# A change to a kernel

A Trainium2 kernel in raw Bass. Each change is traced through the code before it is run; then its result is given, and at the end why.

## The inputs

From the reference program:

~~~python
D_MODEL = 1024
BATCH = 1
SEQ = 1024
DEPTH = 1
DEC_BATCH = 8
DEC_SEQ = 8
PAST_LEN = 8192
PAGE_SIZE = 128
N_META = 16
H_R = 8
HD_R = 64
C_R = H_R * HD_R
D_W_LORA = 64
D_A_LORA = 64
D_G_LORA = 128
P_R = 3 * C_R + D_W_LORA + D_A_LORA + D_G_LORA
LNX_EPS = 64e-5
H_A = 8
H_KV = 4
HD_A = 64
C_A = H_A * HD_A
C_KV = H_KV * HD_A
H_IDX = 8
D_IDX = 64
TOPK_MAX = 256
P_A = C_A + 2 * C_KV + H_IDX * D_IDX + H_IDX + D_IDX
ROPE_THETA = 500000.0
ROT_FRAC = 4
Q_BLOCK = 128
P_G = 2 * D_MODEL
N_IN = P_R + P_A + P_G
D_FF = ((8 * D_MODEL // 3 + 127) // 128) * 128
CONV_W = 3
RMS_EPS = 1e-6
kernel_name = 'hybrid_rwkv7_dsa_step'
~~~

The reference program's inputs, by name, type and shape:

~~~text
x_prompt: float32 [1, 1024, 1024]
x_sample: float32 [8, 8, 1024]
cache_k: float32 [1, 640, 128, 4, 64]
cache_v: float32 [1, 640, 128, 4, 64]
cache_kidx: float32 [1, 640, 128, 64]
state_rwkv: float32 [1, 8, 8, 64, 64]
state_rwkv_shift: float32 [1, 8, 1792]
state_ffn_conv: float32 [1, 8, 2, 2816]
page_table: int32 [8, 64]
meta_tokens: float32 [16, 1024]
norm1_g: float32 [1, 1024]
w_in: float32 [1, 1024, 5448]
rwkv_mu: float32 [1, 1792]
rwkv_w0: float32 [1, 512]
rwkv_w_w2: float32 [1, 64, 512]
rwkv_a0: float32 [1, 512]
rwkv_w_a2: float32 [1, 64, 512]
rwkv_w_g2: float32 [1, 128, 512]
rwkv_k_k: float32 [1, 512]
rwkv_k_a: float32 [1, 512]
rwkv_r_k: float32 [1, 8, 64]
rwkv_lnx_g: float32 [1, 512]
rwkv_lnx_b: float32 [1, 512]
w_br_rwkv: float32 [1, 512, 1024]
w_br_attn: float32 [1, 512, 1024]
w_out: float32 [1, 1024, 1024]
norm2_g: float32 [1, 1024]
w_up: float32 [1, 1024, 5632]
conv_w: float32 [1, 3, 2816]
conv_b: float32 [1, 2816]
w_down: float32 [1, 2816, 1024]
final_norm_g: float32 [1024]
~~~

## The kernel

This version passes the check below. Parts that the changes do not touch are left out, as marked.

~~~python
import concourse.bass as bass
from concourse import mybir
from contextlib import ExitStack
F32 = mybir.dt.float32
I32 = mybir.dt.int32
U32 = mybir.dt.uint32
ALU = mybir.AluOpType
ACT = mybir.ActivationFunctionType
AX = mybir.AxisListType
D = 1024
KD = D // 128
N_META, SEQ = 16, 1024
TP = N_META + SEQ
# ... lines 14 to 27 left out
def project_attention(nc, I, xT, ident, T, k_out, v_out, ki_out, S):
# ... lines 29 to 31 left out
    with ExitStack() as sc:
        sc.enter_context(nc.cleanup_on_exit())
        W = sc.enter_context(nc.sbuf_tensor("pa_W", [128, 4, KD, NC4], F32))
# ... lines 35 to 46 left out
        PG = sc.enter_context(nc.psum_tensor("pa_PG", [128, 4, 512], F32))
        PT = sc.enter_context(nc.psum_tensor("pa_PT", [128, 12, 128], F32))
        PR = sc.enter_context(nc.psum_tensor("pa_PR", [128, 512], F32))
        written, loaded, w_in, x_in = (
            [nc.alloc_semaphore(name=f"pa_{n}{i}") for i in range(k)]
            for n, k in (("written", 2), ("loaded", 3), ("w_in", 5), ("x_in", 3)))
        (g_in, ident_in, cs_in, gained, summed, rooted, gemm_done, copied, roped, turned, stored, spread,
         levelled) = (
            nc.alloc_semaphore(name=f"pa_{n}")
# ... lines 56 to 230 left out
CH = 64
COLS = [(0, 368), (368, 368), (736, 368)]
def prompt_and_project(nc, I, S, E, T, xT, KX, kx_in, ya_out, ya_dram, PM_dram, shift_out, gates, ident):
# ... lines 234 to 241 left out
    with ExitStack() as sc:
        sc.enter_context(nc.cleanup_on_exit())
        def sb(name, shape, dt=F32):
            return sc.enter_context(nc.sbuf_tensor(f"dp_{name}", shape, dt))
# ... lines 246 to 251 left out
        P = sb("P", [128, 4, TP])
# ... lines 253 to 259 left out
        W = sb("W", [128, 2, KD, 256])
# ... lines 261 to 268 left out
        names = ("small_in", "later_in", "dotted", "rectified", "weighted", "scored", "peaked", "expd", "normed", "tiled",
                 "untiled", "summed", "placed", "zeroed", "padded", "turned",
                 "gathered", "masked", "spread", "early_in", "indexed", "product", "copied", "mixed", "sent", "packed", "same_in",
                 "tallied", "totalled")
        (small_in, later_in, dotted, rectified, weighted, scored, peaked, expd, normed, tiled, untiled, summed, placed,
         zeroed, padded, turned, gathered, masked, spread, early_in, indexed, product, copied, mixed, sent, packed,
         same_in, tallied, totalled) = (nc.alloc_semaphore(name=f"dp_{n}") for n in names)
        w_in, gate_out, pm_out, spilled = (
            [nc.alloc_semaphore(name=f"dp_{n}{i}") for i in range(2)]
# ... lines 278 to 280 left out
        HEADS = [(0, None)] + [(j, h) for j in range(1, NQ) for h in range(8)]
# ... lines 282 to 307 left out
        with nc.Block() as block:
            @block.sync
            def _(sp):
# ... lines 311 to 314 left out
                def sends(u):
# ... lines 316 to 321 left out
                    if j == 2 and t < NT:
                        sp.wait_ge(mixed, t + 1)
                        sp.dma_start(PM_dram[t], PMT[:, t % 2]).then_inc(pm_out[t % 2], 16)
                        if t == NT - 1:
                            sp.dma_start(shift_out, SH[:, :, :]).then_inc(sent, 16)
# ... lines 327 to 334 left out
                sp.dma_start(mu[:, :], I["mu"]).then_inc(small_in, 16)
                sp.dma_start(sh[:, :, :], I["shift"]).then_inc(small_in, 16)
# ... lines 337 to 361 left out
                sp.wait_ge(sent, 16)
# ... lines 363 to 502 left out
            def _(act):
# ... lines 504 to 569 left out
                act.wait_ge(zeroed, 1)
                act.wait_ge(small_in, 32)
# ... lines 572 to 594 left out
            def _(pool):
                for i in range(2):
                    pool.memset(PX[:, i, 0:1], 0.0)
                pool.drain().then_inc(zeroed, 1)
# ... lines 599 to 779 left out
def sample_scores(nc, I, E, low, KX, SCT, kx_in, ya_out, sent, PM_dram, SC, ident):
    NR = 4 * 4
    with ExitStack() as sc:
        sc.enter_context(nc.cleanup_on_exit())
        def sb(name, shape, dt=F32):
            return sc.enter_context(nc.sbuf_tensor(f"ss_{name}", shape, dt))
# ... lines 786 to 794 left out
        PW = sc.enter_context(nc.psum_tensor("ss_PW", [128, 2, 512], F32))
        names = ("woven", "turned", "evacuated", "dotted", "rectified", "weighted", "placed", "ready",
                 "own_dotted", "own_rectified", "own_weighted", "own_placed", "own_sent", "low_in")
        (woven, turned, evacuated, dotted, rectified, weighted, placed, ready,
         own_dotted, own_rectified, own_weighted, own_placed, own_sent,
         low_in) = (nc.alloc_semaphore(name=f"ss_{n}") for n in names)
        with nc.Block() as block:
            @block.sync
            def _(sp):
# ... lines 804 to 813 left out
                for p in range(4):
                    sp.wait_ge(placed, 4 * p + 4)
                    for t in range(4):
                        rows = SCT[32 * t:32 * t + 16, p % 2].rearrange("p r n -> p (r n)")
                        early, late = SC[16 * p:16 * p + 16, :], SC[64 + 16 * p:64 + 16 * p + 16, :]
                        if t < 2:
                            sp.dma_start(early[:, 2048 * t:2048 * t + 2048], rows).then_inc(sent[p % 2], 16)
                        elif t == 2:
                            sp.dma_start(early[:, 4096:HALF], rows[:, 0:HALF - 4096]).then_inc(sent[p % 2], 16)
                            sp.dma_start(late[:, 0:6144 - HALF], rows[:, HALF - 4096:]).then_inc(sent[p % 2], 16)
                        else:
                            sp.dma_start(late[:, 6144 - HALF:PAST - HALF], rows).then_inc(sent[p % 2], 16)
# ... lines 826 to 918 left out
            def _(dve):
# ... lines 920 to 925 left out
                def place(r):
                    dve.wait_ge(weighted, r + 1)
                    if r % 4 == 0 and r >= 8:
                        dve.wait_ge(sent[r // 4 % 2], 80)
                    dve.tensor_copy(SCT[:, r // 4 % 2, r % 4, :], PW[:, r % 2, :]).then_inc(placed, 1)
# ... lines 931 to 938 left out
                dve.tensor_copy(SCQ[:, :], PW[:, 0, 0:QS]).then_inc(own_placed, 1)
# ... lines 940 to 948 left out
def rwkv_factors(nc, I, PM_dram, PM, low, F, PL, pats, pats_in, sc_sent):
# ... lines 950 to 955 left out
    with ExitStack() as sc:
        sc.enter_context(nc.cleanup_on_exit())
        def sb(name, shape, dt=F32):
            return sc.enter_context(nc.sbuf_tensor(f"rf_{name}", shape, dt))
# ... lines 960 to 967 left out
        W0, W1, A0, A1, G0, G1, PC = (
            sc.enter_context(nc.psum_tensor(f"rf_P{i}", [128, 512], F32)) for i in range(7))
        PW, PA, PG = (W0, W1), (A0, A1), (G0, G1)
# ... lines 971 to 974 left out
        (small_in, keep_in, hsum_in, k_in, r_in, v_in, squared, sq_done, bounded, rooted, inverted, w_done, a_done,
         g_done, back_done, bonus_done, w_read, a_read, g_read, summed, mapped, normed, bonused, exps,
         bonus_read) = (nc.alloc_semaphore(name=f"rf_{n}") for n in names)
        at = lambda u: (u // 4, u % 4, slice(PARTS[u // 4][0], sum(PARTS[u // 4])), PARTS[u // 4][1])
        with nc.Block() as block:
            @block.sync
            def _(sp):
# ... lines 982 to 986 left out
                for dst, src in ((hback[:, :, :], I["hback32"]), (g2[:, :], I["w_g2"]), (ones[:, :], I["ones_pair"])):
                    sp.dma_start(dst, src).then_inc(small_in, 16)
# ... lines 989 to 993 left out
            def _(pe):
# ... lines 995 to 1001 left out
                def square_sums():
                    pe.wait_ge(hsum_in, 16)
                    for c in range(4):
                        pe.wait_ge(squared, c + 1)
# ... lines 1006 to 1020 left out
                pe.wait_ge(small_in, 16 * 3)
# ... lines 1022 to 1039 left out
            def _(act):
# ... lines 1041 to 1044 left out
                for u in range(NV):
                    j, c, cols, w = at(u)
                    if u == BEFORE:
                        act.wait_ge(k_in, 16)
                        for e in range(4):
                            act.activation(SQ[:, e], PM[:, 4 + e, :], ACT.Square,
                                           scale=vec[:, 2, e:e + 1]).then_inc(squared, 1)
# ... lines 1052 to 1063 left out
                for u in range(NV):
# ... lines 1065 to 1072 left out
                    act.activation(F["G"][:, c, cols], PG[u % 2][:, 0:w], ACT.Copy).then_inc(g_read, 1)
# ... lines 1074 to 1138 left out
def rwkv_chunks(nc, I, PM, F, PL, pats, pats_in, M, soon, s_out, ss_out, yr_dram, ya_dram, SC_dram, gates, ident):
    with ExitStack() as sc:
        sc.enter_context(nc.cleanup_on_exit())
        def sb(name, shape, dt=F32):
            return sc.enter_context(nc.sbuf_tensor(f"rc_{name}", shape, dt))
# ... lines 1144 to 1151 left out
        US = sb("US", [128, 4, CH])
        ST = sb("ST", [128, 4, CH])
        SS = sb("SS", [128, 4, NSEQ, CH])
# ... lines 1155 to 1164 stand in the diff
                 "ss_in", "mean_done", "centred", "squared", "var_done", "var_read", "deviated", "rooted", "back_done",
                 "gated", "yr_ready")
        (started, padded, gram, g_dve, g_act, w1_done, w1_read, wt_read, u_done, u_read, y_done, y_read,
         s_done, s_read, spread, ss_done, ss_read, ss_new, ss_in, mean_done, centred, squared, var_done, var_read,
         deviated, rooted, back_done, gated, yr_ready) = (nc.alloc_semaphore(name=f"rc_{n}") for n in names)
        yr_out = nc.alloc_semaphore(name="rc_yr_out")
        z_ready, q_done, q_read, z_done = (
            [nc.alloc_semaphore(name=f"rc_{n}{i}") for i in range(2)]
# ... lines 1173 to 1178 left out
        HEADS = (slice(0, 64), slice(64, 128))
        YR = F["B"]
        YC = [(256 * b, 256) for b in range(4)] + [(1024, R - 1024)]
        LASTB = len(YC) - 1
        parts = lambda b: [slice(0, 4)] if b == LASTB else [slice(0, 2), slice(2, 4)]
# ... lines 1184 to 1186 left out
        before = lambda c: sum(levels(x) for x in range(c % 2, c, 2))
# ... lines 1188 to 1200 left out
        with nc.Block() as block:
            @block.sync
            def _(sp):
                sp.dma_start(SS[:, :, :, :], I["state"]).then_inc(ss_in, 16)
                sp.wait_ge(ss_new, 4)
                sp.dma_start(ss_out, SS[:, :, :, :]).then_inc(soon["sent"], 16)
                for b in range(LASTB):
                    c, w = YC[b]
                    if b == 3:
# ... lines 1210 to 1212 left out
                        sp.dma_start(M["YT"][:, 0], yr_dram[:, :, 0:W3]).then_inc(soon["yr_in"], 16)
                        for i in range(2):
                            sp.dma_start(M["WM"][:, i, :], I["wb"][:, i]).then_inc(soon["wm_in"][i], 16)
                            for j in range(2):
                                sp.dma_start(M["G"][:, 2 * i + j, :], gates[KD * j + i][:, 0:W3]
                                             ).then_inc(soon["g_in"][2 * i + j], 16)
                            if i == 0:
                                sp.dma_start(M["YT"][:, 1], ya_dram[:, :, 0:W3]).then_inc(soon["ya_in"], 16)
                        for i in range(2):
                            sp.dma_start(M["XR"][:, i, :], I["xt"][:, i, 0:W3]).then_inc(soon["xr_in"][i], 16)
                        sp.wait_ge(y_done, SHORT)
                        sp.dma_start(M["SC"], SC_dram).then_inc(soon["sc_in"], 16)
                    sp.wait_ge(yr_ready, b + 1)
                    sp.dma_start(yr_dram[:, :, c:c + w], F["G"][:, :, c:c + w]).then_inc(
                        yr_out if b < 2 else soon["sent"], 16)
                sp.wait_ge(s_read, 17)
                sp.dma_start(s_out, ST[:, :, :]).then_inc(soon["sent"], 16)
                c, w = YC[LASTB]
                sp.wait_ge(yr_ready, LASTB + 1)
                sp.dma_start(yr_dram[:, :, c:c + w], F["G"][:, :, c:c + w]).then_inc(soon["sent"], 16)
# ... lines 1233 to 1243 left out
            def _(pe):
# ... lines 1245 to 1250 left out
                def corners(s, at, lhsT, rhs, home):
                    for e in range(2):
                        for b in range(2):
                            p = 2 * b + e
                            for g in range(2):
                                held, out = HEADS[g], HEADS[g ^ b]
# ... lines 1257 to 1263 stand in the diff
                both = lambda c: lambda g, p: read_and_erase(c, g, p)
                def gram_b(n):
# ... lines 1266 to 1385 left out
                def variance(b, P):
                    w = YC[b][1]
                    pe.wait_ge(squared, min(2 * b + 2, 9))
# ... lines 1389 to 1391 left out
                def back(b, h, P):
                    w = YC[b][1]
                    pe.wait_ge(rooted, b + 1)
# ... lines 1395 to 1400 stand in the diff
                    x, n = c + 1, c + 2
                    chain = c >= 0
                    ahead = 0 <= x < NCK and levels(x) > 2
# ... lines 1404 to 1426 left out
                    if c >= 4:
# ... lines 1428 to 1433 left out
                        if stage == 2:
                            back(b, 0, C1)
# ... lines 1436 to 1446 left out
                    if c >= 4:
# ... lines 1448 to 1451 left out
                        if stage == 2:
                            pe.wait_ge(gated, 2 * b + 1)
                            back(b, 1, C1)
# ... lines 1455 to 1464 stand in the diff
                    c, w = YC[b]
                    ps = parts(b)[h]
                    act.wait_ge(centred, 2 * b + h + 1)
                    if b:
                        act.wait_ge(var_done, b)
                    act.activation(SQ[:, ps, 0:w], YR[:, ps, c:c + w], ACT.Square).then_inc(squared, 1)
# ... lines 1471 to 1474 left out
                for c in range(-2, NCK):
# ... lines 1476 to 1500 left out
                        act.wait_ge(gram, 4 * n + 4)
                        act.activation(BK[:, kept(n)], halves(G1), ACT.Copy).then_inc(g_act, 1)
                    if c >= 4 and c % 4 == 0:
# ... lines 1504 to 1509 stand in the diff
                    "p (o n) -> p o n", o=1).to_broadcast([128, 4, 128])
                one = lambda i: masks[:, i:i + 1, :].to_broadcast([128, 4, CH])
# ... lines 1512 to 1525 left out
                def level_q(n, l):
# ... lines 1527 to 1529 left out
                    dve.tensor_tensor(in_banks(Q2[:, s]), square_of(s), mask, ALU.mult)
                    dve.tensor_copy(in_banks(ZT2[:, s]), turned_of(s))
                    dve.drain().then_inc(q_read[s], 1)
                def level_z(n, l):
# ... lines 1534 to 1536 left out
                    dve.tensor_tensor(z, z, square_of(s), ALU.add).then_inc(z_ready[s], 1)
# ... lines 1538 to 1575 left out
                def gate(b, h, P):
                    c, w = YC[b]
                    ps = parts(b)[h]
                    n = ps.stop - ps.start
                    dve.wait_ge(back_done, 2 * b + h + 1)
                    z = in_parts((big, big2)[h][:, :, :].rearrange("p b n -> p (b n)"), n, w)
                    dve.tensor_tensor(z, YR[:, ps, c:c + w], in_parts(P, n, w), ALU.mult)
                    dve.drain().then_inc(gated, 1)
                    for i, p in enumerate(range(4)[ps]):
                        dve.scalar_tensor_tensor(z[:, i], z[:, i], lng[:, p:p + 1], F["RKK"][:, p, c:c + w],
                                                 ALU.mult, ALU.add)
                    dve.drain()
                    dve.tensor_tensor(F["G"][:, ps, c:c + w], z, F["G"][:, ps, c:c + w], ALU.mult)
                    if ps.stop == 4:
                        dve.drain().then_inc(yr_ready, 1)
                dve.wait_ge(pats_in, 16 * 6)
                dve.wait_ge(started, 1)
                for c in range(-2, NCK):
# ... lines 1594 to 1615 left out
                    if c >= 4:
# ... lines 1617 to 1621 left out
                        if stage == 2:
                            gate(b, 0, C1)
# ... lines 1624 to 1633 left out
                    if c >= 4:
# ... lines 1635 to 1638 left out
                            invert(b)
                        if stage == 2:
                            gate(b, 1, C1)
# ... lines 1642 to 1651 stand in the diff
BY_POOL, LISTED, FLIP, F0 = 12, 3, 12, 14
CUTS = ((0, 0), (0, 7), (1, 4))
CHUNKS = ((0, 8), (8, 16), (16, NF))
# ... lines 1655 to 1657 left out
W3 = 368
def merge_tiles(base, arena):
    return {
        "HT": base[:, 0:NF * W3].rearrange("p (f n) -> p f n", f=NF),
# ... lines 1662 to 1667 left out
        "YT": arena[:, 4416:7360].rearrange("p (j k n) -> p j k n", j=2, k=4),
        "G": arena[:, 7360:8832].rearrange("p (i n) -> p i n", i=4),
        "WM": arena[:, 8832:10880].rearrange("p (i n) -> p i n", i=2),
# ... lines 1671 to 1684 left out
def tail(nc, I, S, M, soon, gates, yr_dram, ya_dram, v_out, conv_out, y, ident):
    W = W3
    PW = TP - 2 * W
    HALF_F = NF // 2
    H = W // 2
    with ExitStack() as sc:
        sc.enter_context(nc.cleanup_on_exit())
        def sb(name, shape, dt=F32):
            return sc.enter_context(nc.sbuf_tensor(f"tl_{name}", shape, dt))
        KV, SC, VAL, IDX, YT, G, WM, XR = (M[n] for n in ("KV", "SC", "VAL", "IDX", "YT", "G", "WM", "XR"))
        slot256 = lambda i: M["rest"][0:64, 256 * i:256 * i + 256]
        VB, IB, keep, key, hit0, hit1 = (slot256(i) for i in range(6))
        K2, PG2, H2a, H2b, ROW2 = (M["rest"][:, 1536 + 128 * i:1664 + 128 * i] for i in range(5))
        HT, X1, XN, TQ, C, BC, SQ = (M[n] for n in ("HT", "X1", "XN", "TQ", "C", "BC", "SQ"))
        cst, cw, gains = (M[n] for n in ("cst", "cw", "gains"))
# ... lines 1700 to 1723 left out
        QF, E8 = sb("QF", [128, 2, 2, 128]), sb("E8", [64, 2, 128])
        P = sb("P", [128, 2, NK])
        PTS = sb("PTS", [128, 2, 3, 128])
# ... lines 1727 to 1734 stand in the diff
        WS, TX, HB = (M[n] for n in ("WS", "TX", "HB"))
        part1, part2, part3, part5 = (M["parts"][:, i] for i in range(4))
        AA = T[:, :, :, :].rearrange("p a i n -> p (a i n)")[:, 0:2 * 386].rearrange("p (a n) -> p a n", a=2)
# ... lines 1738 to 1757 stand in the diff
        freed = [nc.alloc_semaphore(name=f"tl_freed{i}") for i in range(3)]
# ... lines 1759 to 1766 stand in the diff
                order += [("branch", g, u) for u in range(16)] + [("out", g, t) for t in range(KD)]
            if 0 < g < 3:
                order += [("rows", g - 1, i) for i in range(6)]
# ... lines 1770 to 1777 left out
        LAST_BANKS = ((K1, PSS, PY), (PSUM_S, BANK_A, BANK_B))
# ... lines 1779 to 1805 left out
        with nc.Block() as block:
            @block.sync
            def _(sp):
                def load_wm(i):
# ... lines 1810 to 1813 left out
                    if q < KD:
                        sp.wait_ge(branched, 16 * ((i - 2) // 16) + 2 * q + 2)
                    else:
                        sp.wait_ge(projected, KD * ((i - 2) // 16) + q - KD + 1)
                    src = I["wb"][:, m] if m < KD else I["wo"][:, m - KD]
                    sp.dma_start(WM[:, i % 2, :], src).then_inc(wm_in[i % 2], 16)
                def load_gate(u):
# ... lines 1821 to 1823 left out
                    sp.wait_ge(merged, u - 3)
                    sp.dma_start(G[:, u % 4, :], gates[KD * (i % 2) + i // 2][:, col(g)]).then_inc(g_in[u % 4], 16)
                def load_x(i):
                    if i < 2:
                        return
                    sp.wait_ge(x1_done, 16 * ((i - 2) // KD) + (i - 2) % KD + 1)
                    sp.dma_start(XR[:, i % 2, :], I["xt"][:, i % KD, col(i // KD)]).then_inc(xr_in[i % 2], 16)
# ... lines 1831 to 1846 left out
                def load_block(n):
                    if n < 2:
                        sp.wait_ge(b_done, 2 * NF - 1 + n)
                    elif n == 2:
                        sp.wait_ge(branched, 48)
# ... lines 1852 to 1857 left out
                for g in range(3):
                    if g == 1:
                        sp.wait_ge(branched, 16)
                    if g == 2:
                        sp.wait_ge(summed, 16)
                    if g:
                        sp.dma_start(YT[:, 0], yr_dram[:, :, col(g)]).then_inc(yr_in, 16)
                        load_wm(16 * g)
                        load_gate(16 * g)
                        w = W if g < 2 else PW
                        sp.dma_start(YT[:, 1, :, 0:w], ya_dram[:, :, W * g:W * g + w]).then_inc(ya_in, 16)
                    else:
                        sp.wait_ge(sent, 16 * 5)
                        sp.dma_start(late[:, :], I["late"]).then_inc(late_in, 16)
                        for dst, src in ((ones[:, :], I["ones_all"]), (gains, I["gains"])):
                            sp.dma_start(dst, src).then_inc(small_in, 16)
# ... lines 1874 to 1878 left out
                    if g == 0:
                        for dst, src in ((pti[0:64, :], I["pt_query"]), (pti[64:128, :], I["pt_query"]),
                                         (own[:, :], I["own"]), (QTS[:, :, :], S["qT"]), (KTS[:, :, :], S["kT"]),
                                         (VN[:, :], v_out[TP:R, :])):
                            sp.dma_start(dst, src).then_inc(list_in, 16)
# ... lines 1884 to 1905 left out
                for b, (r, n) in enumerate(row_blocks):
                    sp.wait_ge(last_read, b + 1)
                    sp.wait_ge(last_scaled, b + 1)
                    sp.dma_start(y[W * 2 + r:W * 2 + r + n, :], LROW[0:n, b, :]).then_inc(last_out, 16)
                for i in range(2):
                    sp.wait_ge(y_out[i], 16 * 6)
                sp.wait_ge(last_out, 16 * 3)
                sp.wait_ge(conv_sent, 16)
            @block.tensor
            def _(pe):
# ... lines 1916 to 1920 left out
                def sum_tile(n, t):
                    pe.wait_ge(squared, KD * n + t + 1)
                    if t == 0 and n:
                        pe.wait_ge(rooted, n)
                    pe.matmul(PSUM_S[:, 0:W], ones[:, :], SQ[:, t % 2, :], start=t == 0,
                              stop=t == KD - 1).then_inc(sq_used, 1)
                def sums(n, first):
# ... lines 1928 to 1931 left out
                    pe.wait_ge(totalled, (LAST - 1) * (n - BY_PE + 1))
                    pe.wait_ge(rooted, n)
                    pe.matmul(PSUM_S[:, 0:W], ones[:, :], TOTAL[:, :], start=True, stop=False).then_inc(sq_used, 1)
# ... lines 1935 to 1941 stand in the diff
                            pe.wait_ge(wm_in[i % 2], 16 * (i // 2 + 1))
                        if t == 0:
                            pe.wait_ge((yr_in, ya_in)[j], 16 * (g + 1))
                            if g == 2 and j == 1:
                                pe.wait_ge(joined, 1)
                        out = take("branch", g, u)
                        for k in range(4):
                            o = 512 * j + 128 * k
                            last = pe.matmul(out[:, 0:W], WM[:, i % 2, o:o + 128], YT[:, j, k, :],
                                             start=k == 0, stop=k == 3)
                        last.then_inc(branched, 1)
                def project(g):
                    for t in range(KD):
                        i = 16 * g + KD + t
                        pe.wait_ge(wm_in[i % 2], 16 * (i // 2 + 1))
                        out = take("out", g, t)
                        for k in range(KD):
                            if t == 0:
                                pe.wait_ge(merged, 16 * g + 2 * k + 2)
                            last = pe.matmul(out[:, 0:W], WM[:, i % 2, 128 * k:128 * k + 128], MT[:, k, :],
                                             start=k == 0, stop=k == KD - 1)
                        last.then_inc(projected, 1)
# ... lines 1964 to 1981 left out
                def last_rows():
                    pe.wait_ge(gained, 6)
# ... lines 1984 to 1987 left out
                    pe.wait_ge(gained, KD)
                    last_turn(6, (0, 1, 2))
                    for b in range(3):
                        last_turn(7, (b,)).then_inc(last_turned, 1)
                    pe.wait_ge(d_taken, 2 * NBL)
                    pe.wait_ge(totalled, (LAST - 1) * 3 + LAST)
                    pe.wait_ge(squared, KD * 6)
# ... lines 1995 to 1997 left out
                    last.then_inc(last_summed, 1)
# ... lines 1999 to 2128 left out
                for g in range(3):
                    branch(g)
                    if g == 0:
                        pe.wait_ge(small_in, 32)
# ... lines 2133 to 2137 left out
                    for f in range(NF):
                        if g == 1 and f == FLIP:
                            pe.wait_ge(rows_done, 1)
                            pe.transpose(PSS[:, 0:128], ROW2, ident[:, :]).then_inc(flipped, 1)
                        for j in range(2):
                            if g == 1 and f >= F0:
                                s = 2 * (f - F0) + j
                                if s == 0:
                                    pe.wait_ge(list_in, 16 * 6)
# ... lines 2147 to 2158 left out
                for n in range(NBL):
                    block3(n)
                    if n == NBL - 3:
# ... lines 2162 to 2165 left out
                        pe.wait_ge(gained, 2)
                        for t in range(2):
                            last_turn(t, range(3))
                    if n == NBL - 2:
                        pe.wait_ge(gained, 4)
                        for t in range(2, 4):
                            last = last_turn(t, range(3))
                        last.then_inc(last_turned, 1)
# ... lines 2174 to 2196 left out
            def _(act):
                def square(i):
# ... lines 2199 to 2205 left out
                    act.wait_ge(x1_done, i + 1)
# ... lines 2207 to 2209 left out
                    act.activation(to, X1[:, t, :], ACT.Square).then_inc(squared, 1)
# ... lines 2211 to 2226 left out
                def read_a(g, f):
# ... lines 2228 to 2247 left out
                    else:
                        q = pa[:, PW:W].rearrange("p (b q) -> p b q", q=QS)
# ... lines 2250 to 2252 left out
                        act.activation(CL[:, f, 0, :], pa[:, PW - 2:PW], ACT.Copy)
# ... lines 2254 to 2268 left out
                def slot(s):
# ... lines 2270 to 2276 left out
                    if s >= 2 and s % 2 == 0 and s < 34:
# ... lines 2278 to 2281 left out
                        act.activation(P[:, h % 2, :], PSS[:, 0:NK], ACT.Exp, bias=st[:, h % 2, 1:2],
                                       scale=HD ** -0.5, accum_out=st[:, h % 2, 2:3])
                        act.drain().then_inc(expd, 1)
                    if s >= 3 and s % 2 == 1 and s < 35:
# ... lines 2286 to 2289 left out
                        act.activation(PTS[:, h % 2, 0:2, :], PY[:, 0:256].rearrange("p (t c) -> p t c", t=2),
                                       ACT.Copy)
                        act.activation(PTS[0:TS, h % 2, 2, :], PY[0:TS, 256:384], ACT.Copy)
# ... lines 2293 to 2317 left out
                    act.activation(CC[:, f % 2, :], CC[:, f % 2, :], ACT.Gelu).then_inc(curved3, 1)
                def open_gate(i):
                    act.wait_ge(g_in[i % 4], 16 * (i // 4 + 1))
# ... lines 2321 to 2327 stand in the diff
                    for t in range(KD):
                        square(16 * g + t)
                    root(2 * g)
# ... lines 2331 to 2371 left out
                act.wait_ge(last_summed, 1)
                act.wait_ge(xn_done, KD * 5)
                act.activation(RS[:, 0:2], SUM3[:, 0:2], ACT.Sqrt, bias=eps[:, 0:1], scale=1.0 / D)
                act.activation(RS[0:112, 2:3], SUM3[0:112, 2:3], ACT.Sqrt, bias=eps[0:112, 0:1],
                               scale=1.0 / D).then_inc(last_rooted, 1)
                act.wait_ge(last_inverted, 1)
                act.wait_ge(last_turned, 1)
                for b, (r, n) in enumerate(row_blocks):
                    act.activation(LROW[0:n, b, 0:512], LAST_BANKS[0][b][0:n, :], ACT.Copy,
                                   scale=RS[0:n, b:b + 1]).then_inc(last_read, 1)
            @block.gpsimd
            def _(pool):
                pool.wait_ge(sent, 16 * 5)
                pool.memset(AL[:, :], 0.0)
                pool.memset(eps[:, :], EPS)
                pool.drain().then_inc(zeroed, 1)
# ... lines 2388 to 2406 left out
                pool.wait_ge(x1_done, 24)
# ... lines 2408 to 2452 left out
            def _(dve):
# ... lines 2454 to 2469 left out
                def branch(g, u):
# ... lines 2471 to 2473 left out
                    dve.wait_ge(g_ready, i + 1)
                    dve.wait_ge(branched, i + 1)
# ... lines 2476 to 2484 left out
                    dve.drain().then_inc(merged, 1)
                def project(g, t):
                    i = KD * g + t
                    dve.wait_ge(xr_in[i % 2], 16 * (i // 2 + 1))
                    dve.wait_ge(projected, i + 1)
                    dve.tensor_tensor(X1[:, t, :], XR[:, i % 2, :], bank("out", g, t)[:, 0:W], ALU.add)
                    dve.drain().then_inc(x1_done, 1)
                    dve.drain().then_inc(freed[use["out", g, t] % 3], 1)
                def add_down(g, t):
                    dve.wait_ge(half_done, 2 * KD * g + 2 * t + 2)
                    dve.tensor_tensor(X1[:, t, :], X1[:, t, :], bank("down", g, t)[:, 0:W], ALU.add)
                    dve.drain().then_inc(x1_done, 1)
                    dve.drain().then_inc(freed[use["down", g, t] % 3], 1)
                def total(n, t):
                    if n >= BY_PE and 1 <= t < LAST + (n == 5):
                        dve.wait_ge(squared, KD * n + t + 1)
# ... lines 2501 to 2511 left out
                def lists():
                    dve.tensor_scalar(IDX[64:128, :], IDX[64:128, :], float(HALF), None, ALU.add)
                    dve.drain().then_inc(listed, 1)
                    dve.wait_ge(list_in, 16 * 6)
# ... lines 2516 to 2622 left out
                def multiply(n):
# ... lines 2624 to 2629 left out
                    dve.tensor_tensor(to[:, 0:PW], CC[:, f % 2, 0:PW], BB[:, f % 2, 0:PW], ALU.mult)
                    dve.tensor_tensor(to[:, PW:W].rearrange("p (b q) -> p b q", q=QS),
                                      CC[:, f % 2, PW:PW + 80].rearrange("p (b q) -> p b q", q=10)[:, :, 2:10],
                                      BB[:, f % 2, PW:W].rearrange("p (b q) -> p b q", q=QS), ALU.mult)
# ... lines 2634 to 2660 left out
                def take_rest(n):
                    what = BLOCKS3[n]
                    if what[0] == "up":
# ... lines 2664 to 2670 left out
                        m = PW - H
                        dve.tensor_tensor(AA[:, f % 2, 2 + H:2 + PW], part2[:, n % 2, 0:m], BANK_D[:, 0:m], ALU.add)
# ... lines 2673 to 2676 left out
                    else:
# ... lines 2678 to 2685 left out
                        if what[1] == 2:
                            dve.drain().then_inc(x1_done, 2)
                def gain(p):
                    for t in (2 * p, 2 * p + 1):
                        if t % 2:
                            dve.wait_ge(right_done, NBL - 3 + p)
# ... lines 2692 to 2701 stand in the diff
                            dve.wait_ge(sc_in, 16)
                            dve.wait_ge(late_in, 16)
                            dve.wait_ge(sent, 16 * 5)
# ... lines 2705 to 2722 left out
                    if g == 0:
                        dve.wait_ge(small_in, 32)
# ... lines 2725 to 2744 left out
                    for t in range(KD):
# ... lines 2746 to 2753 left out
                        if g == 0:
                            if t == 0:
                                steps(62, 64)
# ... lines 2757 to 2762 stand in the diff
                    at_once = BLOCKS3[n] == ("down", 2, 0)
                    if after_up:
                        convolve(BLOCKS3[n - 1][1])
# ... lines 2766 to 2782 left out
                dve.wait_ge(last_rooted, 1)
                dve.reciprocal(RS[:, 0:2], RS[:, 0:2])
                dve.reciprocal(RS[0:112, 2:3], RS[0:112, 2:3])
                dve.drain().then_inc(last_inverted, 1)
                for b, (r, n) in enumerate(row_blocks):
                    dve.wait_ge(last_turned, b + 2)
                    dve.tensor_scalar(LROW[0:n, b, 512:D], LAST_BANKS[1][b][0:n, :], RS[0:n, b:b + 1], None,
                                      ALU.mult).then_inc(last_scaled, 1)
def program(nc, I, O, stop=99):
    ctx = ExitStack()
    with ctx:
        def sb(name, shape, dt=F32):
            return ctx.enter_context(nc.sbuf_tensor(name, shape, dt))
# ... lines 2796 to 2802 left out
        SC = scratch("SC_dram", (128, HALF))
# ... lines 2804 to 2813 left out
        SCT = early[:, 4096:8192].rearrange("p (a r n) -> p a r n", a=2, r=4)
        F = {n: early[:, 4 * R * i:4 * R * i + 4 * R].rearrange("p (c r) -> p c r", c=4)
             for i, n in enumerate(("B", "G", "RKK"))}
# ... lines 2817 to 2823 stand in the diff
            T = {"QT": sh("QT", [128, 4, R]), "QIT": early[:, 8832:13248].rearrange("p (c r) -> p c r", c=4),
                 "KT": PML.rearrange("p (a n) -> p a n", a=2),
                 "KIT": sh("KIT", [128, R]), "V": sh("V", [128, NB, 256]), "WI": sh("WI", [128, NB, 8])}
# ... lines 2827 to 2832 left out
        M = merge_tiles(base, arena)
        with ExitStack() as hold:
            def sr(name, shape):
                return hold.enter_context(nc.sbuf_tensor(name, shape, F32))
            PL = sr("PL", [128, 4, 25])
            pats = {"masks": sr("masks", [128, 18, CH]), "seqm": sr("seqm", [128, NSEQ]), "lng": sr("lng", [128, 4]),
# ... lines 2839 to 2844 stand in the diff
def shape_constants():
    import numpy as np
    f = np.float32
# ... lines 2848 to 2952 left out
~~~

## The check

Each version is built for the chip and then run in the instruction-level simulator with its race detector on. The run must end, and the outputs must be finite and agree with the reference within bounds. A version can fail by a data race, a semaphore race, a deadlock, NaN or inf, wrong values, a read of memory that it has not written, or a refusal by the build. The simulator fills memory that was never written with NaN and refuses most reads of bytes that still belong to an earlier tile.

## Change 1, to the kernel above

~~~diff
--- before.py
+++ after.py
@@ -1155,10 +1155,10 @@
         big, big2 = (sb(n, [128, NSEQ, CH]) for n in ("big", "big2"))
         var = sb("var", [8, 2, 256])
         SQ = sb("SQ", [128, 4, 256])
-        LV = sc.enter_context(nc.psum_tensor("rc_LV", [128, 2, 2, 512], F32))
+        LV = (sc.enter_context(nc.psum_tensor("rc_LV", [128, 2, 512], F32)), soon["banks"])
         G0, G1, C0, C1 = (sc.enter_context(nc.psum_tensor(f"rc_P{i}", [128, 512], F32)) for i in range(4))
-        square_of = lambda s: LV[:, s, :, 0:2 * CH].rearrange("p b (e n) -> p b e n", e=2)
-        turned_of = lambda s: LV[:, s, :, 2 * CH:4 * CH].rearrange("p b (e n) -> p b e n", e=2)
+        square_of = lambda s: LV[s][:, :, 0:2 * CH].rearrange("p b (e n) -> p b e n", e=2)
+        turned_of = lambda s: LV[s][:, :, 2 * CH:4 * CH].rearrange("p b (e n) -> p b e n", e=2)
         in_banks = lambda t: t.rearrange("p (b e) n -> p b e n", b=2)
         names = ("started", "padded", "gram", "g_dve", "g_act", "w1_done", "w1_read", "wt_read", "u_done",
                  "u_read", "y_done", "y_read", "s_done", "s_read", "spread", "ss_done", "ss_read", "ss_new",
@@ -1257,7 +1257,7 @@
                                 if home:
                                     held, out = out, held
                                 o = at + CH * e
-                                last = pe.matmul(LV[out, s, b, o:o + CH], lhsT(held, p), rhs(held, p), start=True, stop=True)
+                                last = pe.matmul(LV[s][out, b, o:o + CH], lhsT(held, p), rhs(held, p), start=True, stop=True)
                     return last
                 eye = lambda g, p: masks[g, EYE, :]
                 of = lambda c, i: lambda g, p: rows(c, g, i, p)
@@ -1395,6 +1395,15 @@
                     for n, p in enumerate(range(4)[parts(b)[h]]):
                         last = pe.matmul(P[:, w * n:w * n + w], hback[:, p, :], var[:, b % 2, 0:w], start=True, stop=True)
                     last.then_inc(back_done, 1)
+                def first_merge(j, out):
+                    if j == 0:
+                        pe.wait_ge(soon["wm_in"][0], 16)
+                    pe.wait_ge(soon[("yr_in", "ya_in")[j]], 16)
+                    for k in range(4):
+                        o = 512 * j + 128 * k
+                        last = pe.matmul(out[:, 0:W3], M["WM"][:, 0, o:o + 128], M["YT"][:, j, k, :],
+                                         start=k == 0, stop=k == 3)
+                    last.then_inc(soon["branched"], 1)
                 pe.wait_ge(pats_in, 16 * 6)
                 pe.wait_ge(started, 1)
                 for c in range(-2, NCK):
@@ -1455,10 +1464,12 @@
                     if ahead:
                         level_z(x, 4)
                 mean(LASTB, 0, G0)
-                back(LASTB - 1, 0, LV[:, 0, 0])
-                back(LASTB - 1, 1, LV[:, 0, 1])
+                back(LASTB - 1, 0, LV[0][:, 0])
+                back(LASTB - 1, 1, LV[0][:, 1])
                 variance(LASTB, G1)
+                first_merge(0, LV[1][:, 0])
                 back(LASTB, 0, C1)
+                first_merge(1, LV[1][:, 1])
             @block.scalar
             def _(act):
                 def squares(b, h):
@@ -1504,6 +1515,10 @@
                         squares(c // 4 - 1, 1)
                 squares(LASTB, 0)
                 root(LASTB)
+                for u in range(4):
+                    act.wait_ge(soon["g_in"][u], 16)
+                    act.activation(M["G"][:, u, :], M["G"][:, u, :], ACT.Sigmoid)
+                    act.drain().then_inc(soon["g_ready"], 1)
             @block.vector
             def _(dve):
                 two = lambda i: masks[:, i:i + 2, :].rearrange("p a n -> p (a n)").rearrange(
@@ -1642,10 +1657,10 @@
                     if ahead:
                         level_z(x, 4)
                 centre(LASTB, 0, G0)
-                gate(LASTB - 1, 0, LV[:, 0, 0])
-                gate(LASTB - 1, 1, LV[:, 0, 1])
+                gate(LASTB - 1, 0, LV[0][:, 0])
                 variance(LASTB, G1)
                 invert(LASTB)
+                gate(LASTB - 1, 1, LV[0][:, 1])
                 gate(LASTB, 0, C1)
 NF = DFF // 128
 NK = TOPK + TS
@@ -1727,8 +1742,9 @@
         st = sb("st", [128, 2, 4])
         YQ = sb("YQ", [128, 256])
         YAS = sb("YAS", [128, 4, TS])
-        R0, R1, R2, PSUM_S, K0, K1, PSS, PY = (
-            sc.enter_context(nc.psum_tensor(f"tl_P{i}", [128, 512], F32)) for i in range(8))
+        R0, R1 = soon["banks"][:, 0], soon["banks"][:, 1]
+        R2, PSUM_S, K0, K1, PSS, PY = (
+            sc.enter_context(nc.psum_tensor(f"tl_P{i}", [128, 512], F32)) for i in range(6))
         RB, KB, PV = (R0, R1, R2), (K0, K1), PSUM_S
         WARM = sb("WARM", [128, 1])
         RAW = [WU[:, 0], WU[:, 1], M["raw"]]
@@ -1738,20 +1754,20 @@
         CC, BB = M["CC"], M["BB"]
         BANK_A, BANK_B, BANK_D, BANK_E = R0, R1, R2, K0
         LROW = WU[:, :, :].rearrange("p i n -> p (i n)")[:, 0:3 * D].rearrange("p (b n) -> p b n", b=3)
-        names = ("small_in", "list_in", "late_in", "zeroed", "branched", "merged",
+        names = ("small_in", "list_in", "late_in", "zeroed", "merged",
                  "projected", "x1_done", "squared",
                  "totalled", "sq_used", "rooted", "xn_done", "turned", "row_read", "a_done",
                  "a_read", "b_done", "b_read", "convolved", "curved", "ht_done", "half_done", "conv_in", "conv_last", "conv_sent",
                  "listed", "moved", "keyed", "spread", "rows_done", "flipped", "placed_list", "q_ready", "k_turned",
                  "evacuated", "q_scored", "peaked", "expd", "normed", "tiled", "untiled", "summed", "y_kept", "y_turned", "y_done", "joined",
-                 "g_ready", "gained", "last_turned", "last_summed", "last_rooted", "last_inverted", "last_read",
+                 "gained", "last_turned", "last_summed", "last_rooted", "last_inverted", "last_read",
                  "last_scaled", "last_out", "a_made", "a_taken", "b_made", "b_taken", "d_made", "d_taken", "e_made",
                  "e_taken", "right_done", "tx_done", "edged", "a_right", "tapped", "conv3", "curved3", "multiplied", "pair_done")
-        (small_in, list_in, late_in, zeroed, branched, merged, projected, x1_done, squared,
+        (small_in, list_in, late_in, zeroed, merged, projected, x1_done, squared,
          totalled, sq_used, rooted, xn_done, turned, row_read, a_done, a_read, b_done, b_read, convolved, curved, ht_done,
          half_done, conv_in, conv_last, conv_sent, listed, moved, keyed, spread, rows_done, flipped, placed_list, q_ready,
          k_turned, evacuated, q_scored, peaked, expd, normed, tiled, untiled, summed, y_kept, y_turned, y_done, joined,
-         g_ready, gained, last_turned, last_summed, last_rooted, last_inverted, last_read, last_scaled, last_out,
+         gained, last_turned, last_summed, last_rooted, last_inverted, last_read, last_scaled, last_out,
          a_made, a_taken, b_made, b_taken, d_made, d_taken, e_made, e_taken, right_done, tx_done, edged, a_right,
          tapped, conv3, curved3, multiplied, pair_done) = (
              nc.alloc_semaphore(name=f"tl_{n}") for n in names)
@@ -1759,8 +1775,8 @@
         wu_in, wd_in, kv_in, y_out, raw_in, sum_made = (
             [nc.alloc_semaphore(name=f"tl_{n}{i}") for i in range(k)]
             for n, k in (("wu_in", 2), ("wd_in", 3), ("kv_in", 4), ("y_out", 2), ("raw_in", 3), ("sum_made", 4)))
-        wm_in, g_in, xr_in, yr_in, ya_in, sc_in, sent = (
-            soon[n] for n in ("wm_in", "g_in", "xr_in", "yr_in", "ya_in", "sc_in", "sent"))
+        wm_in, g_in, xr_in, yr_in, ya_in, sc_in, sent, branched, g_ready = (
+            soon[n] for n in ("wm_in", "g_in", "xr_in", "yr_in", "ya_in", "sc_in", "sent", "branched", "g_ready"))
         order = []
         for g in range(4):
             if g < 3:
@@ -1935,7 +1951,7 @@
                     for t in range(LAST, KD):
                         sum_tile(n, t)
                 def branch(g):
-                    for u in range(16):
+                    for u in range(0 if g else 2, 16):
                         t, j = u // 2, u % 2
                         i = 16 * g + t
                         if j == 0:
@@ -2321,7 +2337,7 @@
                     act.activation(G[:, i % 4, :], G[:, i % 4, :], ACT.Sigmoid)
                     act.drain().then_inc(g_ready, 1)
                 for g in range(3):
-                    for u in range(16):
+                    for u in range(0 if g else 4, 16):
                         open_gate(16 * g + u)
                     if g == 0:
                         act.wait_ge(zeroed, 1)
@@ -2692,10 +2708,6 @@
                         dve.tensor_scalar(XN[:, t, :], X1[:, t, :], gains[:, 1, t:t + 1], None,
                                           ALU.mult).then_inc(gained, 1)
                 for g in range(3):
-                    if g == 2:
-                        dve.wait_ge(ya_in, 48)
-                        dve.tensor_copy(YT[:, 1, :, PW:W], YAS[:, :, :])
-                        dve.drain().then_inc(joined, 1)
                     for u in range(16):
                         branch(g, u)
                         if g == 0 and u == 1:
@@ -2757,6 +2769,10 @@
                             if t < KD - 1:
                                 steps(64 + 2 * t, 66 + 2 * t)
                     total(2 * g + 1, KD - 1)
+                    if g == 1:
+                        dve.wait_ge(ya_in, 48)
+                        dve.tensor_copy(YT[:, 1, :, PW:W], YAS[:, :, :])
+                        dve.drain().then_inc(joined, 1)
                     scale(2 * g + 1)
                 for n in range(NBL):
                     after_up = n > 0 and BLOCKS3[n - 1][0] == "up"
@@ -2817,7 +2833,7 @@
         signals = lambda n, k: [nc.alloc_semaphore(name=f"{n}{i}") for i in range(k)]
         kx_in, ya_out, sc_sent = signals("kx_in", 2), signals("ya_out", 2), signals("sc_sent", 2)
         soon = {"wm_in": signals("wm_in", 2), "g_in": signals("g_in", 4), "xr_in": signals("xr_in", 2)}
-        soon.update({n: nc.alloc_semaphore(name=n) for n in ("yr_in", "ya_in", "sc_in", "sent")})
+        soon.update({n: nc.alloc_semaphore(name=n) for n in ("yr_in", "ya_in", "sc_in", "sent", "branched", "g_ready")})
         with ExitStack() as hold:
             def sh(name, shape):
                 return hold.enter_context(nc.sbuf_tensor(name, shape, F32))
@@ -2839,6 +2855,7 @@
                     "pairs": sr("pairs", [128, 128]), "hsum": sr("hsum", [128, 4, 8]), "hback": sr("hback", [8, 4, 128])}
             pats_in = nc.alloc_semaphore(name="pats_in")
             rwkv_factors(nc, I, PM_dram, PM, low, F, PL, pats, pats_in, sc_sent)
+            soon["banks"] = ctx.enter_context(nc.psum_tensor("banks", [128, 2, 512], F32))
             rwkv_chunks(nc, I, PM, F, PL, pats, pats_in, M, soon, O["state_p"], O["state_s"], yr_dram, ya_dram, SC, gates,
                         ident)
         tail(nc, I, S, M, soon, gates, yr_dram, ya_dram, O["v"], O["conv"], O["y"], ident)
~~~

### Trace

1. The diff, hunk by hunk.
- a. `LV` becomes a pair: `rc_LV` [128,2,512] (2 banks) and `soon["banks"]`; `square_of` and `turned_of` index `LV[s]`.
- b. `corners` writes `LV[s][out, b, ...]`.
- c. New `first_merge(j, out)` on PE: waits `wm_in[0]`, `yr_in`/`ya_in`; four matmuls; increments `soon["branched"]`.
- d. PE end: `first_merge(0, LV[1][:,0])` after `variance(LASTB, G1)`, `first_merge(1, LV[1][:,1])` after `back(LASTB, 0, C1)`.
- e. ACT end: four Sigmoids on `M["G"][:, u]`, waiting `g_in[u]`, incrementing `g_ready`.
- f. DVE end: `gate(LASTB-1, 1, ...)` moves after `variance` and `invert(LASTB)`.
- g. Tail: `R0, R1` are the two `banks`; six other PSUM tensors.
- h. `branched` and `g_ready` come from `soon` (names, tuple, unpacking).
- i. Tail PE `branch(0)` starts at u=2; ACT `open_gate` at u=4.
- j. The DVE `joined` copy into `YT[:,1,:,PW:W]` moves from the start of g=2 to before `scale(3)` in g=1.
- k. `program` allocates the two semaphores and `banks` in `ctx`.

2. PSUM space. `rwkv_factors` holds 7 banks, and `banks` is allocated after it returns. `rwkv_chunks`: 2 (`banks`) + 2 (`rc_LV`) + 4 = 8. Tail: 2 + 6 = 8. Both fit the 8 banks. `first_merge` writes 368 fp32 columns, under 512. The names list and the tuple each lose the same two entries.

3. Do the semaphore counts carry over? `branched` is 2 on entering the tail, and tail PE adds u=2..15, giving 16 after g=0, as `sp.wait_ge(branched, 16)` expects. In `load_wm`, i=2 waits `branched>=2`, met by the two merges that read `WM[:,0]`. `g_ready` is 4 on entry, and `open_gate(4)` makes it 5, matching `dve.wait_ge(g_ready, i+1)`. Tail PE u=2 gives t=1, j=0, so it waits `wm_in[1]>=16`. The `t == 0` waits dropped for g=0 are `yr_in` and `ya_in`; PE made both in `first_merge` earlier in its own stream. Banks: `RB = (R0,R1,R2)` and `use % 3`; `order` begins with ("branch",0,0), ("branch",0,1), so R0 and R1, which are `LV[1][:,0]` and `LV[1][:,1]`. The body of `take` is left out.

4. Can the DMAs that `first_merge` waits for be blocked by PE? They sit in `if b == 3:` on SP, behind `yr_ready>=3` and lines 1210 to 1212 (left out). Blocks 0..2 are gated inside the chunk loop (stage 2 of b=2 at c=14), before the end section. `sp.wait_ge(y_done, SHORT)` comes after those loads. No cycle there. The ACT waits on `g_in[u]` are met by the same loads, and each semaphore has one DMA, so 16 means landed.

5. Does `first_merge` overwrite `LV[1]` while DVE still reads it? The last DVE reads of `square_of(1)` and `turned_of(1)` are in `level_q`/`level_z` inside the loop. PE `variance(4)` waits `squared>=min(10,9)=9`. ACT `squares(4,0)` increments it after `centred>=9`. DVE `centre(LASTB,0,G0)` follows the whole loop in the DVE queue. The Trainium skill, page "PSUM — Partial Sum Buffer", gives the VectorE queue as strict FIFO and warns that only engine-attached or drain increments signal completion. `level_q` ends in a drain and `level_z` carries `then_inc`; the increment inside `centre` is left out. The chain runs from DVE loop end to `centred` 9, `squared` 9, then PE. The write is ordered after the reads.

6. Bank conflicts at the end. While `first_merge` writes the `banks`, DVE reads `LV[0]`, G1 and C1, all other banks. `back(4,0,C1)` wrote C1 behind `rooted>=5` before, and still does.

7. The DVE reorder (f): what depended on `gate(3,1)` coming before `variance(4)` and `invert(4)`?
- `var[:, b%2]`: block 3 uses slot 1, read by PE `back(3,0)` and `back(3,1)`; block 4 uses slot 0. DVE `variance(4)` and `invert(4)` write slot 0, last read by `back(2,1)`, which `gate(2,1)` waited for with `back_done>=6`. No overlap.
- `back_done`: `gate(3,0)` waits 7, `gate(3,1)` waits 8, `gate(4,0)` waits 9; PE order is unchanged.
- PE `back(4,0,C1)` waits `rooted>=5`. C1 was last read on DVE by `variance(3)` in the loop, which ends in DVE order before `invert(4)`.
- `yr_ready`: `gate(3,1)` gives 4 and `gate(4,0)` gives 5, in the same order as before.
- `big`/`big2`: `gate(3,0)` uses `big`, `gate(3,1)` uses `big2`, `gate(4,0)` uses `big`. Between `gate(3,0)`'s last `tensor_tensor` reading `big` (no drain, as `ps.stop == 2`) and the next write of `big` lie the drains of `gate(3,1)`.
- Cycle? DVE `variance(4)` needs PE `variance(4)`, which follows `back(3,1)`, which waits only `rooted>=4` in the printed lines. No wait on `gated` appears at the end section. The bodies of `invert` and DVE `variance` are left out.

8. The Sigmoid (e). `M["G"]` is `arena[:, 7360:8832]`, written by the DMA and then rewritten in place after `g_in[u]>=16`. The old occupant of those bytes was already cleared for the DMA. `root(LASTB)` precedes it on ACT and touches `var`, a different buffer. The drain carries `g_ready`. In the tail, `load_gate(4)` overwrites `G[:,0]` after `merged>=1`, which follows `g_ready>=1`.

9. The moved `joined` copy (j). It writes `YT[:,1,:,288:368]` (PW = 1040 − 736 = 304, so columns 304..367). Three questions.
- Are the g=1 PE reads of `YT[:,1]` done? DVE `branch(1,15)` waited `branched>=32` earlier in the DVE stream. They are.
- Is `YAS` written? `ya_in` reaches 48 only from the g=2 load, issued after `sp.wait_ge(summed, 16)`. In the old position the copy had the same single wait, plus everything DVE ran before it, including `scale(3)`. Now only `scale(3)` is passed over. The writer of `YAS` (`y_turned`, `y_done`) is left out, so the engine and the wait that order it cannot be quoted. `scale(3)` normalises group 1 and by its name waits on `rooted`.
- Deadlock? The g=2 SP loads before the `ya` load are `summed>=16`, `load_wm(32)` with i−2=30, q=14, so `projected>=8+6+1=15`, and `load_gate(32)` with `merged>=29`. All come from g=1, ahead of the moved copy. SP must also have passed its g=1 section (lines 1884 to 1905, left out). Should that section wait on a product of `scale(3)`, a cycle would form; ("rows", g−1) in `order` places the rows of group 1 inside g=2, after this point. The printed lines show no cycle.
The DMA for g=2 writes columns 0..303 only, disjoint from the copy.

10. `banks` across scopes. It lives in `ctx`, outside both `cleanup_on_exit` scopes, as do `branched` and `g_ready`, so R0 and R1 keep the merge results under one name. Each group begins with `start=k == 0`, and each bank holds one group. DVE tail `branch(0,0)` reads R0 after `branched>=1`.

11. Weighing. No fault follows from the printed lines. The riskiest new access is the earlier read of `YAS`; next is the write into `LV[1]`, closed by `pe.wait_ge(squared, min(2*b+2, 9))`. The residual risk lies in unseen lines: a race on `YAS` if ACT writes it, or a cycle through SP's g=1 section. The forecast is a pass.

Verdict before the run: it passes the check (chance of passing: 70 in 100).

### Result

The version passed the check. It also gave the right result on a Trainium2 chip.

## Why change 1 passed

A near version read memory that it had not written, or went out of bounds:

~~~text
RuntimeError: Attempt to read data for psum tensor tl_P2 (id: 22) accessed memory that's potentially conflicting with
  - rc_LV (line 1158, 
~~~

From that version to this one (the hunks that bear on the fault; 2 others are left out):

~~~diff
--- before.py
+++ after.py
@@ -1156,8 +1156,8 @@
         var = sb("var", [8, 2, 256])
         SQ = sb("SQ", [128, 4, 256])
-        LV = sc.enter_context(nc.psum_tensor("rc_LV", [128, 2, 2, 512], F32))
+        LV = (sc.enter_context(nc.psum_tensor("rc_LV", [128, 2, 512], F32)), soon["banks"])
         G0, G1, C0, C1 = (sc.enter_context(nc.psum_tensor(f"rc_P{i}", [128, 512], F32)) for i in range(4))
-        square_of = lambda s: LV[:, s, :, 0:2 * CH].rearrange("p b (e n) -> p b e n", e=2)
-        turned_of = lambda s: LV[:, s, :, 2 * CH:4 * CH].rearrange("p b (e n) -> p b e n", e=2)
+        square_of = lambda s: LV[s][:, :, 0:2 * CH].rearrange("p b (e n) -> p b e n", e=2)
+        turned_of = lambda s: LV[s][:, :, 2 * CH:4 * CH].rearrange("p b (e n) -> p b e n", e=2)
         in_banks = lambda t: t.rearrange("p (b e) n -> p b e n", b=2)
         names = ("started", "padded", "gram", "g_dve", "g_act", "w1_done", "w1_read", "wt_read", "u_done",
@@ -1465,10 +1465,10 @@
                         level_z(x, 4)
                 mean(LASTB, 0, G0)
-                back(LASTB - 1, 0, LV[:, 0, 0])
-                back(LASTB - 1, 1, LV[:, 0, 1])
+                back(LASTB - 1, 0, LV[0][:, 0])
+                back(LASTB - 1, 1, LV[0][:, 1])
                 variance(LASTB, G1)
-                first_merge(0, LV[:, 1, 0])
+                first_merge(0, LV[1][:, 0])
                 back(LASTB, 0, C1)
-                first_merge(1, LV[:, 1, 1])
+                first_merge(1, LV[1][:, 1])
             @block.scalar
             def _(act):
@@ -1743,6 +1743,7 @@
         YQ = sb("YQ", [128, 256])
         YAS = sb("YAS", [128, 4, TS])
-        PSUM_S, K0, R0, R1, R2, K1, PSS, PY = (
-            sc.enter_context(nc.psum_tensor(f"tl_P{i}", [128, 512], F32)) for i in range(8))
+        R0, R1 = soon["banks"][:, 0], soon["banks"][:, 1]
+        R2, PSUM_S, K0, K1, PSS, PY = (
+            sc.enter_context(nc.psum_tensor(f"tl_P{i}", [128, 512], F32)) for i in range(6))
         RB, KB, PV = (R0, R1, R2), (K0, K1), PSUM_S
         WARM = sb("WARM", [128, 1])
@@ -2855,4 +2856,5 @@
             pats_in = nc.alloc_semaphore(name="pats_in")
             rwkv_factors(nc, I, PM_dram, PM, low, F, PL, pats, pats_in, sc_sent)
+            soon["banks"] = ctx.enter_context(nc.psum_tensor("banks", [128, 2, 512], F32))
             rwkv_chunks(nc, I, PM, F, PL, pats, pats_in, M, soon, O["state_p"], O["state_s"], yr_dram, ya_dram, SC, gates,
                         ident)
~~~

The exposed place is the hand-over of PSUM data between two scopes. `first_merge` writes two banks at the end of `rwkv_chunks`, tail PE skips those groups (`range(0 if g else 2, 16)`), and tail DVE reads them with no write of its own.

The rule comes from the check and the message: most reads are refused while the bytes still belong to an earlier tensor. The near version wrote `LV[:, 1, 0]` and `LV[:, 1, 1]` of the four-bank `rc_LV`. It then listed `PSUM_S, K0, R0, R1, ...`, which makes `R0` the tensor `tl_P2`, likely so that it lands on `rc_LV`'s third bank. The message names that pair: `tl_P2` read, conflicting with `rc_LV`. The reader is likely DVE `branch(0, 0)`; the message does not name it.

Here `soon["banks"] = ctx.enter_context(nc.psum_tensor("banks", [128, 2, 512], F32))` outlives both scopes. `first_merge` writes `LV[1]`, and `R0, R1 = soon["banks"][:, 0], soon["banks"][:, 1]` reads the same tensor, after `dve.wait_ge(branched, i + 1)`. `rc_LV` remains with two banks but holds no merge result. Space is 2+2+4 = 8 banks, then 2+6 = 8.

The near version on a chip: not run.

The trace in hindsight. The forecast was right. Step 10 decided it: `banks` keeps the merge results "under one name", with step 3 matching counts and banks. Step 11 ranked `YAS` riskiest and omitted this hand-over, where the near version failed.

False: step 9, "`YT[:,1,:,288:368]`"; PW = 1040 − 736 = 304, so 304:368, as its own bracket says.

Resting on left-out lines or a guess: step 3 (`take`, `use`, `q`), step 4 (c=14), step 5 (`centre`), step 7 (C1's last reader, `invert`, `variance`, `root`), step 8 ("already cleared"), step 9 (`YAS` writer, `q=14`, SP's g=1 section).

The pass settles both open doubts for these runs: no race on `YAS` was reported and no cycle formed through SP.

To carry over. When work is hoisted into an earlier scope and its PSUM result is read in a later one, check that writer and reader use one tensor allocated outside both scopes. Most reads through a new tensor placed over the same bank, before that tensor is written, are refused by the simulator.
